# A change to a kernel

A Trainium2 kernel in Tile. Each change is traced through the code before it is run; then its result is given, and at the end why.

## The inputs

From the reference program:

~~~python
D_MODEL = 1024
BATCH = 1
SEQ = 1024
DEPTH = 1
CHUNK = 64
Q_BLOCK = 128
D_A = D_MODEL // 2
HEAD_A = 64
H_A = D_A // HEAD_A
DECAY_RANK = 64
AAA_RANK = 64
D_B = D_MODEL // 2
HEAD_B = 64
H_B = D_B // HEAD_B
RWKV_COLS = 4 * D_A + DECAY_RANK + AAA_RANK
FOX_COLS = 4 * D_B + H_B
GATE_COLS = 2 * D_MODEL
IN_COLS = RWKV_COLS + FOX_COLS + GATE_COLS
RMS_EPS = 1e-6
LNX_EPS = 64e-5
kernel_name = 'hybrid_rwkv7_fox_gated_block'
_first_inputs = setup_inputs
_narrow_inputs = setup_inputs
~~~

The reference program's inputs, by name, type and shape:

~~~text
x: float32 [1, 1024, 1024]
norm_g: float32 [1, 1024]
w_in: float32 [1, 1024, 6280]
shift_mu: float32 [1, 2176]
w_lora_up: float32 [1, 64, 512]
w0: float32 [1, 512]
a_lora_up: float32 [1, 64, 512]
a0: float32 [1, 512]
k_k: float32 [1, 512]
k_a: float32 [1, 512]
r_k: float32 [1, 8, 64]
lnx_w: float32 [1, 512]
lnx_b: float32 [1, 512]
f_bias: float32 [1, 8]
q_norm_g: float32 [1, 64]
k_norm_g: float32 [1, 64]
w_out_a: float32 [1, 512, 1024]
w_out_b: float32 [1, 512, 1024]
w_out: float32 [1, 1024, 1024]
final_norm_g: float32 [1024]
~~~

## The kernel

This version passes the check below. Parts that the changes do not touch are left out, as marked.

~~~python
import math
from contextlib import ExitStack, contextmanager, nullcontext
import concourse.bass as bass
import concourse.tile as tile
from concourse import bass_isa, mybir
from concourse._compat import with_exitstack
from concourse.masks import make_identity
F32 = mybir.dt.float32
F32R = mybir.dt.float32r
BF16 = mybir.dt.bfloat16
I32 = mybir.dt.int32
AF = mybir.ActivationFunctionType
ALU = mybir.AluOpType
AX = mybir.AxisListType
PSUM = bass.MemoryType.PSUM
P = 128
S = 1024
D = 1024
KD = D // P
DA = 512
NP = DA // P
C = 64
NCH = S // C
HALF = 512
RMS_EPS = 1e-6
LNX_EPS = 64e-5
KAPPA = math.exp(-0.5)
COL_WD = 1536
COL_RGATE = 1664
COL_FQ = 2176
COL_FK = COL_FQ + 512
COL_FV = COL_FQ + 1024
COL_FGATE = COL_FQ + 1536
COL_FF = COL_FQ + 2048
COL_GA = 4232
COL_GB = 5256
WB = 3
RB = 1
EWB = 4
YWB = 2
XB = 2
VB = 3
CBB = 1
XNB = 2
PRB = 3
QNB = 1
QKFIRST = True
LATER = 1000000
PLACE = {
    "pw0_0": 179, "pw0_1": 294, "pw1_0": 398, "pw1_1": 502,
}
PACE = 0.3
PHPOOL = True
APACE = 0
APACE0 = 0.0
RTAGS = ["pj", "pj", "y"]
FTAGS = ["pj", "pj", "aux"]
TTAGS = ["pj", "misc", "aux", "pj", "misc", "late", "xus"]
PQTAG = ["late", "xus"]
SCTAGS = ["misc"]
YB = 2
NORMPOOL = (0,)
HSPLIT = 1
HDVE = 0
LSPLIT = 4
PACE0 = 0.0
WA1 = 0
MGB = 3
NQEARLY = True
ATTFIRST = True
T1B = 3
RFILL = [5, 5, 3, 3]
FPRE = [1, 0, 0, 2]
FFILL = [1, 2, 2, 0]
def rsqrt_newton(nc, y, x, t):
    nc.vector.tensor_scalar(t.bitcast(I32), x.bitcast(I32), 1, None, op0=ALU.arith_shift_right)
    nc.vector.tensor_scalar(
        y.bitcast(I32), t.bitcast(I32), -1.0, float(0x5F3759DF), op0=ALU.mult, op1=ALU.add
    )
    for _ in range(3):
        nc.vector.tensor_mul(t, y, y)
        nc.vector.scalar_tensor_tensor(t, t, -0.5, x, op0=ALU.mult, op1=ALU.mult)
        nc.vector.scalar_tensor_tensor(y, t, 1.5, y, op0=ALU.add, op1=ALU.mult)
# ... lines 84 to 90 left out
):
# ... lines 92 to 94 left out
    cpool = ctx.enter_context(tc.tile_pool(name="cpool", bufs=1))
    wpool = ctx.enter_context(tc.tile_pool(name="wpool", bufs=2))
    opool = ctx.enter_context(tc.tile_pool(name="opool", bufs=1))
    dp = ctx.enter_context(tc.tile_pool(name="dp", bufs=2, space=bass.MemoryType.DRAM))
    pp = ctx.enter_context(tc.tile_pool(name="pp", bufs=1, space=PSUM))
    bulk_tags = ["pj"]
    def ps_pj(name):
        tag = bulk_tags.pop(0)
        bulk_tags.append(tag)
        return pp.tile([P, HALF], F32, tag=tag, name=name, bufs=2 if tag in ("pj", "misc") else 1)
    def ps_aux(name):
        return pp.tile([P, HALF], F32, tag="aux", name=name, bufs=1)
    def ps_misc(name, tag="misc"):
        return pp.tile([P, HALF], F32, tag=tag, name=name, bufs=2 if tag == "misc" else 1)
    @contextmanager
    def order(offset):
        tc.cur_priority += offset
        yield
        tc.cur_priority -= offset
    bulk = [0, 0]
    @contextmanager
    def bulky():
        with order(LATER):
            bulk[0] = tc.cur_priority
            yield
            bulk[1] = tc.cur_priority
    @contextmanager
    def among(f):
        if f is None:
            yield
            return
        back, here = tc.cur_priority, int(bulk[0] + f * (bulk[1] - bulk[0]))
        tc.cur_priority = here
        yield
        tc.cur_priority += back - here
    hpool = ctx.enter_context(tc.tile_pool(name="hpool", bufs=1, side="right"))
    hTH = hpool.tile([P, KD, S], F32R, tag="hTH", name="hTH")
    hTL = hpool.tile([P, KD, S], F32R, tag="hTL", name="hTL")
    xctx = ctx.enter_context(ExitStack())
    xpool = xctx.enter_context(tc.tile_pool(name="xpool", bufs=1))
    xts = [xpool.tile([P, D], F32, tag=f"xt{b}", name=f"xt{b}") for b in range(8)]
    for b in range(4):
        nc.sync.dma_start(xts[b], x2[b * P : (b + 1) * P, :])
    ident = cpool.tile([P, P], F32, tag="ident", name="ident")
    make_identity(nc, ident)
    rows = xpool.tile([P, P], F32, tag="rows", name="rows")
    nc.vector.memset(rows, 0.0)
    off = {}
    n_rows = 0
    def add_rows(name, src, eng=nc.gpsimd):
        nonlocal n_rows
        n = src.shape[0]
        off[name] = n_rows
        eng.dma_start(rows[n_rows : n_rows + n, : src.shape[1]], src)
        n_rows += n
    def by128(v):
        return v.rearrange("(a b) -> a b", b=P)
    grow = xpool.tile([KD, P], F32, tag="grow", name="grow")
    nc.scalar.dma_start(grow, by128(norm_g[0]))
    gcol = cpool.tile([P, KD], F32, tag="gcol", name="gcol")
    pg = ps_misc("pg")
    nc.tensor.transpose(pg[:, :KD], grow, ident[:KD, :KD])
    nc.vector.tensor_copy(gcol, pg[:, :KD])
    add_rows("mu", by128(shift_mu[0]), nc.scalar)
    add_rows("w0", by128(w0[0]), nc.scalar)
# ... lines 160 to 170 left out
    held = []
    def split_w(wH, wL, w):
        before = held[-WB] if len(held) >= WB else None
        with tc.issue_after(before.ins) if before is not None else nullcontext():
            nc.scalar.copy(wH, w)
        for j in range(LSPLIT):
            k = slice(j * w.shape[1] // LSPLIT, (j + 1) * w.shape[1] // LSPLIT)
            nc.gpsimd.tensor_sub(wL[:, k], w[:, k], wH[:, k])
        held.append(None)
    def emptied(ins, n=1):
        for j in range(n):
            held[-1 - j] = ins
    def load_w(src, nk, name):
        wH = wpool.tile([P, KD, P], F32R, tag="wH", name=f"wH_{name}", bufs=WB)[:, :nk, :]
        wL = wpool.tile([P, KD, P], F32R, tag="wL", name=f"wL_{name}", bufs=WB)[:, :nk, :]
        w = wpool.tile([P, KD, P], F32, tag="w", name=f"w_{name}", bufs=RB)[:, :nk, :]
        nc.sync.dma_start(w, src.rearrange("(k p) c -> p k c", p=P))
        split_w(wH, wL, w)
        return wH, wL
    def load_w2(src, name):
        wH = wpool.tile([P, 4, 2 * P], F32R, tag="wH", name=f"wH_{name}", bufs=WB)
        wL = wpool.tile([P, 4, 2 * P], F32R, tag="wL", name=f"wL_{name}", bufs=WB)
        w = wpool.tile([P, 4, 2 * P], F32, tag="w", name=f"w_{name}", bufs=RB)
        nc.sync.dma_start(w, src.rearrange("(k p) c -> p k c", p=P))
        split_w(wH, wL, w)
        return [(wH[:, :, j * P : (j + 1) * P], wL[:, :, j * P : (j + 1) * P]) for j in range(2)]
    w_first = {"wa": load_w(w_in2[:, COL_WD : COL_WD + P], KD, "wa")}
    for b in range(4, 8):
        nc.sync.dma_start(xts[b], x2[b * P : (b + 1) * P, :])
    w_first["k0"] = load_w(w_in2[:, 4 * P : 5 * P], KD, "k0")
    HD_ = D // 2
    for n in range(2):
        ss = xpool.tile([P, 4, 4], F32, tag="ss", name=f"ss{n}", bufs=2)
        for j in range(4):
            xt = xts[4 * n + j]
            sq = xpool.tile([P, D], F32, tag=f"sq{j % 2}", name=f"sq{n}_{j}")
            nc.scalar.activation(sq[:, :HD_], xt[:, :HD_], AF.Square, accum_out=ss[:, 0, j : j + 1])
            nc.vector.tensor_tensor_reduce(
                sq[:, HD_:], xt[:, HD_:], xt[:, HD_:], 1.0, 0.0, ALU.mult, ALU.add, ss[:, 1, j : j + 1]
            )
        nc.vector.tensor_add(ss[:, 1], ss[:, 0], ss[:, 1])
        nc.vector.tensor_scalar(ss[:, 0], ss[:, 1], 1.0 / D, RMS_EPS, op0=ALU.mult, op1=ALU.add)
        rsqrt_newton(nc, ss[:, 2], ss[:, 0], ss[:, 3])
        for j in range(4):
            xt, r = xts[4 * n + j], ss[:, 2, j : j + 1]
            if j % 2:
                scaled = nc.scalar.activation(xt, xt, AF.Copy, scale=r)
            else:
                nc.vector.tensor_scalar(xt, xt, r, None, op0=ALU.mult)
    def transposed(n, ks):
        for k in ks:
            ph = ps_misc(f"ph{n}_{k}", ("misc", "aux", "misc", "late", "misc", "xus", "misc", "y")[k])
            for j in range(4):
                nc.tensor.transpose(ph[:, j * P : (j + 1) * P], xts[4 * n + j][:, k * P : (k + 1) * P], ident)
            hs = slice(n * HALF, (n + 1) * HALF)
            nc.scalar.activation(hTH[:, k, hs], ph, AF.Copy, scale=gcol[:, k : k + 1])
            nc.vector.scalar_tensor_tensor(
                hTL[:, k, hs], ph, gcol[:, k : k + 1], hTH[:, k, hs], op0=ALU.mult, op1=ALU.subtract
            )
    transposed(0, range(3))
    col = cpool.tile([P, P], F32, tag="col", name="col")
    pc = ps_misc("pc")
    nc.tensor.transpose(pc[:, :P], rows, ident)
    nc.vector.tensor_copy(col, pc[:, :P])
    def cs(name, j=0, n=1):
        return col[:, off[name] + j : off[name] + j + n]
    doff = {}
    n_d = n_rows
    def derive(name, src, m, a, n):
        nonlocal n_d
        doff[name] = n_d
        nc.vector.tensor_scalar(col[:, n_d : n_d + n], src, m, a, op0=ALU.mult, op1=ALU.add)
        n_d += n
    def dc(name, j=0):
        return col[:, doff[name] + j : doff[name] + j + 1]
    derive("om", cs("mu", 0, 17), -1.0, 1.0, 17)
    derive("gmu", cs("mu", 13, 4), 0.5, 0.0, 4)
    derive("gom", cs("mu", 13, 4), -0.5, 0.5, 4)
    derive("hw0", cs("w0", 0, 4), 0.5, 0.0, 4)
    derive("ha0", cs("a0", 0, 4), 0.5, 0.0, 4)
    derive("nkk", cs("kk", 0, 4), -1.0, 0.0, 4)
    derive("hkk", cs("kk", 0, 4), 0.5, 0.0, 4)
    derive("hka", cs("ka", 0, 4), 0.5, 0.0, 4)
    derive("oka", cs("ka", 0, 4), -0.5, 1.0, 4)
    gqk = cpool.tile([P, 1], F32, tag="gqk", name="gqk")
    nc.vector.scalar_tensor_tensor(gqk, cs("qg"), -0.125, cs("kg"), op0=ALU.mult, op1=ALU.mult)
    transposed(0, range(3, KD))
    transposed(1, range(KD))
    xctx.close()
    laid_ = []
    def laid(ins):
        laid_.append(ins.ins)
    def not_before(first, name):
        if name not in PLACE:
            return
        for ins in first:
            tc.add_manual_dep(
                ins, laid_[PLACE[name]].name,
                mybir.DependencyInfo(mybir.DependencyClass.NoSync, mybir.DependencyReason.DATA),
                reason="not_before",
            )
    def project(ps, wH, wL, rH, rL, n, nk=KD):
        ts_ = slice(n * HALF, (n + 1) * HALF)
        for k in range(nk):
            nc.tensor.matmul(ps, wH[:, k, :], rH[:, k, ts_], start=(k == 0), stop=False)
            nc.tensor.matmul(ps, wH[:, k, :], rL[:, k, ts_], start=False, stop=False)
            laid(nc.tensor.matmul(ps, wL[:, k, :], rH[:, k, ts_], start=False, stop=(k == nk - 1)))
    yab = dp.tile([8, P, S], F32, tag="yab", name="yab", bufs=1)
    gab = dp.tile([24, P, S], F32, tag="gab", name="gab", bufs=1)
    HS = [slice(0, HALF), slice(HALF, S)]
    A, B = slice(0, 64), slice(64, 128)
    mixpool = []
    def mix(ct, dst, name, gate=False, then=None):
        with tc.issue_after(scaled.ins) if name == "r0" else nullcontext():
            wH, wL = w_first[name] if name in w_first else load_w(w_in2[:, ct * P : (ct + 1) * P], KD, name)
        mu = dc("gmu", ct - 13) if gate else cs("mu", ct)
        om = dc("gom", ct - 13) if gate else dc("om", ct)
        last = zcol
        for n in range(2):
            ps = ps_pj(f"ps_{name}{n}")
            with order(WA1 if name == "wa" and n else 0):
                project(ps, wH, wL, hTH, hTL, n)
            t1 = mixpool[0].tile([P, HALF], F32, tag="t1", name=f"t1_{name}{n}", bufs=T1B)
            e = nc.scalar.activation(t1, ps, AF.Copy, scale=om)
            if n == 1 and name not in w_first:
                emptied(e)
            o = dst(n)
            nc.vector.scalar_tensor_tensor(
                o[:, 1:], ps[:, : HALF - 1], mu, t1[:, 1:], op0=ALU.mult, op1=ALU.add
            )
            nc.vector.scalar_tensor_tensor(o[:, 0:1], last, mu, t1[:, 0:1], op0=ALU.mult, op1=ALU.add)
            if n == 0:
                last = mixpool[0].tile([P, 1], F32, tag="last", name=f"last_{name}", bufs=2)
                nc.vector.tensor_copy(last, ps[:, HALF - 1 : HALF])
            if then is not None:
                then(n, o)
    zcol = cpool.tile([P, 1], F32, tag="zcol", name="zcol")
    nc.vector.memset(zcol, 0.0)
    def gate_tile(j):
        def new(n):
            return opool.tile([P, HALF], F32, tag="gt", name=f"gt{j}_{n}", bufs=1)
        def store(n, t):
            nc.scalar.dma_start(gab[j, :, HS[n]], t)
        if 16 <= j < 20:
            def silu(n, t):
                th = mixpool[0].tile([P, HALF], F32, tag="t1", name=f"gth{j}_{n}", bufs=T1B)
                nc.scalar.activation(th, t, AF.Tanh)
                nc.vector.scalar_tensor_tensor(t, th, 1.0, t, op0=ALU.add, op1=ALU.mult)
                store(n, t)
            mix(13 + j - 16, new, f"gg{j}", gate=True, then=silu)
            return
        c0 = COL_GA + j * P if j < 16 else COL_FGATE + (j - 20) * P
        wH, wL = load_w(w_in2[:, c0 : c0 + P], KD, f"gg{j}")
        for n in range(2):
            ps = ps_pj(f"ps_gg{j}_{n}")
            project(ps, wH, wL, hTH, hTL, n)
            t = new(n)
            e = nc.scalar.activation(t, ps, AF.Tanh, scale=0.5)
            if n == 1:
                emptied(e)
# ... lines 331 to 334 left out
    def fill(n, off=LATER):
        with order(off):
            for _ in range(n):
                if gates:
                    gate_tile(gates.pop(0))
    UC = NCH // 2
    HB = 32
    epc, rpc = ctx.enter_context(ExitStack()), ctx.enter_context(ExitStack())
    ep = epc.enter_context(tc.tile_pool(name="ep", bufs=1, side="right"))
    qp = ctx.enter_context(tc.tile_pool(name="qp", bufs=1))
    rp = rpc.enter_context(tc.tile_pool(name="rp", bufs=1))
    mixpool.append(ep)
    mask = rp.tile([P, P], F32, tag="mask", name="mask")
    nc.gpsimd.memset(mask, 1.0)
# ... lines 349 to 355 left out
    d0 = ep.tile([P, UC, C + 1], BF16, tag="d0", name="d0")
    nc.gpsimd.memset(d0, 1.0)
    nc.gpsimd.memset(d0[:, :, 0:1], 0.0)
    def ew(name):
        return ep.tile([P, UC * (C + 1)], F32, tag="ew", name=name, bufs=EWB)
    def pad(t):
        return t.rearrange("p (c t) -> p c t", t=C + 1)
    def flat(t):
        return t[:, :HALF]
    def ch(t):
        return t[:, :HALF].rearrange("p (c t) -> p c t", t=C)
    def bc(t, n, m):
        return t.unsqueeze(2).broadcast_to([P, n, m])
    lraw = ew("lraw")[:, :DA]
    nc.gpsimd.dma_start(lraw[A], w_lora_up[0])
    nc.gpsimd.dma_start(lraw[B], a_lora_up[0])
    lw = qp.tile([P, 4, DA], F32R, tag="Q", name="lw")
    lup, llo = ({q: lw[:, 2 * k + j, :] for j, q in enumerate("wa")} for k in range(2))
    lin2 = rp.tile([P, 2, S], F32R, tag="AR", name="lin2")
    lin = {q: lin2[:, j, :] for j, q in enumerate("wa")}
    for q, own, other in (("w", A, B), ("a", B, A)):
        nc.scalar.copy(lup[q][own], lraw[own])
        nc.scalar.copy(lup[q][other], lraw[own])
        nc.gpsimd.memset(llo[q][other].bitcast(F32), 0.0)
        nc.gpsimd.tensor_sub(llo[q][own], lraw[own], lup[q][own])
    def split_in(n, t):
        nc.scalar.activation(t[A], t[A], AF.Tanh)
        for q, own, other in (("w", A, B), ("a", B, A)):
            nc.scalar.copy(lin[q][own, HS[n]], t[own])
            nc.vector.tensor_sub(lin[q][other, HS[n]], t[own], lin[q][own, HS[n]])
    mix(12, lambda n: flat(ew(f"wa{n}")), "wa", then=split_in)
    lod = dp.tile([2, NP, P, S], F32, tag="lod", name="lod", bufs=1)
    xd = dp.tile([3, NP, P, S], F32, tag="xd", name="xd", bufs=1)
    def stage(name):
        return ep.tile([P, HALF], F32, tag="t1", name=name, bufs=T1B)
    def lora(p):
        for n in range(2):
            for j, (q, bias) in enumerate((("w", "hw0"), ("a", "ha0"))):
                pl = ps_misc(f"pl_{q}{p}_{n}")
                ps_ = slice(p * P, (p + 1) * P)
                nc.tensor.matmul(pl, lup[q][:, ps_], lin[q][:, HS[n]], start=True, stop=False)
                nc.tensor.matmul(pl, llo[q][:, ps_], lin[q][:, HS[n]], start=False, stop=True)
                t = stage(f"th{q}{p}_{n}")
                nc.scalar.activation(t, pl, AF.Tanh, bias=dc(bias, p), scale=0.5)
                nc.sync.dma_start(lod[j, p, :, HS[n]], t)
    def proj_rkv(p):
        for j, (key, ct) in enumerate((("k", 4 + p), ("r", p), ("v", 8 + p))):
            mix(
                ct, lambda n, k=key: stage(f"{k}x{p}_{n}"), f"{key}{p}",
                then=lambda n, t, j=j: nc.scalar.dma_start(xd[j, p, :, HS[n]], t),
            )
    Tb = rp.tile([P, UC, 2, P], F32, tag="Tb", name="Tb")
    nc.gpsimd.memset(Tb, 0.0)
    def prep(pp_, n):
        u = f"{pp_}_{n}"
        kx = [ep.tile([P, HALF], F32, tag="kx", name=f"kx{u}_{e}", bufs=2) for e in range(2)]
        rx = [ep.tile([P, HALF], F32, tag="rx", name=f"rx{u}_{e}", bufs=2) for e in range(2)]
        vx = ep.tile([P, UC, 2, C], F32, tag="vx", name=f"vx{u}")
        for e in range(2):
            nc.sync.dma_start(kx[e], xd[0, 2 * pp_ + e, :, HS[n]])
            nc.sync.dma_start(rx[e], xd[1, 2 * pp_ + e, :, HS[n]])
            nc.sync.dma_start(vx[:, :, e], ch(xd[2, 2 * pp_ + e, :, HS[n]]))
        lnw = rp.tile([P, P], F32, tag="lnw", name=f"lnw{u}")
        for e, q in ((0, A), (1, B)):
            p = 2 * pp_ + e
            nc.gpsimd.dma_start(lnw[q], lnx_w[:, p * P : (p + 1) * P].broadcast_to([64, P]))
        AR = rp.tile([P, 2, UC, P], F32, tag="AR", name=f"AR{u}")
        Q = qp.tile([P, 2, 2, UC, C], F32, tag="Q", name=f"Q{u}")
        QL = rp.tile([P, 2, 2, UC, C], F32, tag="QL", name=f"QL{u}")
        BKt = rp.tile([P, 2, UC, P], F32, tag="BKt", name=f"BKt{u}")
        SV = rp.tile([P, 2, UC, P], F32, tag="SV", name=f"SV{u}")
        AK = rp.tile([P, UC, P], F32, tag="AK", name=f"AK{u}")
        WC = rp.tile([P, 2, UC], F32, tag="WC", name=f"WC{u}", bufs=2)
        bV = rp.tile([P, UC, P], F32, tag="bV", name=f"bV{u}")
        def tokens(src, g, name):
            ps = ps_misc(name)
            for j in range(4):
                c = 4 * g + j
                nc.tensor.transpose(ps[:, j * P : (j + 1) * P], src[:, c].rearrange("p e t -> p (e t)"), ident)
            return ps
        sq = ep.tile([P, UC, 2, C], F32, tag="prod", name=f"sq{u}")
        for e in range(2):
            nc.scalar.activation(sq[:, :, e], ch(kx[e]), AF.Square, scale=cs("kk", 2 * pp_ + e))
        s2 = rp.tile([P, UC, 2], F32, tag="s2", name=f"s2_{u}")
        s2c = rp.tile([P, UC, 2], F32, tag="s2c", name=f"s2c{u}")
        for g in range(2):
            ps = tokens(sq, g, f"pss{u}_{g}")
            nc.vector.tensor_reduce(
                s2[:, 4 * g : 4 * g + 4].rearrange("p c h -> p (c h)"), ch(ps), axis=AX.X, op=ALU.add
# ... lines 445 to 447 left out
        bo = ep.tile([P, UC, 2, C], F32, tag="prod", name=f"bo{u}")
        late_sc = []
        for e in range(2):
            p, w = 2 * pp_ + e, f"{u}_{e}"
            own, other = (slice(0, C), slice(C, P))[:: 1 - 2 * e]
            ta, th = ew(f"ta{w}"), ew(f"th{w}")
            nc.sync.dma_start(flat(th), lod[0, p, :, HS[n]])
            nc.sync.dma_start(flat(ta), lod[1, p, :, HS[n]])
            sg = ew(f"sg{w}")
            nc.vector.memset(pad(sg)[:, :, 0:1], 0.0)
            nc.vector.tensor_scalar(pad(sg)[:, :, 1:], ch(th), 0.5, 0.5, op0=ALU.mult, op1=ALU.add)
            cum = ew(f"cum{w}")
            nc.vector.tensor_tensor_scan(
                cum, d0.rearrange("p c t -> p (c t)"), sg, 0.0, op0=ALU.mult, op1=ALU.add
            )
            E = ew(f"E{w}")
            nc.scalar.activation(E, cum, AF.Exp, scale=-KAPPA)
            Ei = ew(f"Ei{w}")
            nc.scalar.activation(ch(Ei), pad(cum)[:, :, 1:], AF.Exp, scale=KAPPA)
            nc.vector.tensor_copy(WC[:, e], pad(E)[:, :, C])
            BK = ep.tile([P, UC, P], F32, tag="lt", name=f"BK{w}")
            nc.vector.scalar_tensor_tensor(
                AR[:, e, :, own], pad(E)[:, :, 0:C], dc("nkk", p), ch(kx[e]), op0=ALU.mult, op1=ALU.mult
            )
            nc.vector.tensor_mul(AR[:, e, :, other], pad(E)[:, :, 1:], ch(rx[e]))
            bx = ew(f"bx{w}")
            nc.vector.scalar_tensor_tensor(flat(bx), flat(ta), 1.0, kx[e], op0=ALU.add, op1=ALU.mult)
            nc.vector.scalar_tensor_tensor(
                BK[:, :, own], ch(bx), dc("hkk", p), ch(Ei), op0=ALU.mult, op1=ALU.mult
            )
            nc.vector.tensor_scalar(flat(ta), flat(ta), dc("hka", p), dc("oka", p), op0=ALU.mult, op1=ALU.add)
# ... lines 479 to 505 left out
        for e, _, q1, q2 in half:
# ... lines 507 to 512 left out
        NG = 2 * UC
        lt = ep.tile([4 * NG, HB * HB], F32, tag="lt", name=f"lt{u}")
        lt3 = lt.rearrange("p (s t) -> p s t", t=HB)
        ld = dp.tile([2, 2, NG, HB, HB], F32, tag="ld", name=f"ld{u}")
# ... lines 517 to 523 left out
        bon = rp.tile([P, UC, 2], F32, tag="bon", name=f"bon{u}")
# ... lines 525 to 549 left out
        etmp = rp.tile([4 * NG, 2, 256], F32, tag="etmp", name=f"etmp{u}")
# ... lines 551 to 559 left out
        td = dp.tile([2, 2, NG, HB, HB], F32, tag="td", name=f"td{u}")
# ... lines 561 to 567 left out
        TW = rp.tile([P, HALF], F32, tag="TW", name=f"TW{u}").rearrange("p (g t) -> p g t", t=HB)
        for e, _, q1, q2 in half:
# ... lines 570 to 582 left out
        for e, _, q1, q2 in half:
# ... lines 584 to 590 left out
        for e, _, q1, q2 in half:
            nc.scalar.copy(Tg[q1, :, :, q2], pz[q1, :].rearrange("p (h c t) -> p h c t", h=2, t=HB))
        return dict(AR=AR, Q=Q, BKt=BKt, SV=SV, AK=AK, WC=WC, bV=bV, s2c=s2c, lnw=lnw, pw=mms, sc=late_sc, pt=[])
    states = [rp.tile([P, 2, 2, C], F32, tag=f"state{j}", name=f"state{j}") for j in range(2)]
    for t in states:
        nc.gpsimd.memset(t, 0.0)
    def chain(pp_, n, d):
# ... lines 598 to 600 left out
        yv = rp.tile([P, UC, 2, C], F32, tag="yw", name=f"yv{u}", bufs=YWB)
        xw = rp.tile([P, 4, P], F32, tag="xw", name=f"xw{u}")
        for c in range(UC):
# ... lines 604 to 634 left out
            if gc < NCH - 1:
                po = pp.tile([P, HALF], F32, tag="xus", name=f"po{u}_{c}")
# ... lines 637 to 647 left out
            if c % 4 == 3:
                py = pp.tile([P, HALF], F32, tag="misc", name=f"py{u}_{c}", bufs=2).rearrange("p (c h i) -> p c h i", h=2, i=C)
# ... lines 650 to 660 left out
    def norm_out(pp_, n, d, yv):
        u = f"{pp_}_{n}"
        G = 2 * UC
        st = rp.tile([P, 4, G], F32, tag="st", name=f"stat{u}")
# ... lines 665 to 669 left out
        yq = rp.tile([P, G, C], F32, tag="yw", name=f"yq{u}", bufs=YWB)
# ... lines 671 to 675 left out
        nc.vector.tensor_mul(yf, yf, d["lnw"].unsqueeze(1).broadcast_to([P, UC, P]))
        nc.vector.tensor_add(yf, yf, d["bV"])
        yo = rp.tile([P, 2, HALF], F32, tag="yw", name=f"yo{u}", bufs=YWB)
# ... lines 679 to 687 left out
        for e in range(2):
            p = 2 * pp_ + e
            yg = rp.tile([P, HALF], F32, tag="yg", name=f"yg{u}_{e}")
# ... lines 691 to 693 left out
    HD = 64
    QB = 256
    NEG = 1e30
    vparts = {}
    fpa = []
    def open_early():
        epc.close()
        fpa.append(fpac.enter_context(tc.tile_pool(name="fpa", bufs=1, side="right", reuse_waits="tile")))
    fpac = ctx.enter_context(ExitStack())
    fb = cpool.tile([P, 8], F32, tag="fb", name="fb")
    nc.gpsimd.dma_start(fb, f_bias.broadcast_to([P, 8]))
    lf = cpool.tile([P, 8, 8], F32, tag="lf", name="lf")
    cumd = dp.tile([64, P], F32, tag="cumd", name="cumd", bufs=1)
    identb = cpool.tile([P, P], BF16, tag="identb", name="identb")
    nc.vector.tensor_copy(identb, ident)
    cmask = cpool.tile([P, P], BF16, tag="cmask", name="cmask")
# ... lines 710 to 713 left out
    def project_v(cb):
        VC = 264
        KH = KD // 2
        ncol = VC if cb == 0 else 256
        c0 = COL_FV + 256 * cb
        vs_ = []
        for p in (2 * cb, 2 * cb + 1):
            vparts[p] = fpa[0].tile([P, 8, 2, P], F32R, tag="V", name=f"V{p}", bufs=VB)
            vs_.append(vparts[p])
        parts = []
        for kh in range(2):
            rs_ = slice(kh * KH * P, (kh + 1) * KH * P)
            wH = wpool.tile([P, KH, VC], F32R, tag="wH", name=f"wvH{cb}_{kh}", bufs=WB)[:, :, :ncol]
            wL = wpool.tile([P, KH, VC], F32R, tag="wL", name=f"wvL{cb}_{kh}", bufs=WB)[:, :, :ncol]
            w = wpool.tile([P, KH, VC], F32, tag="w", name=f"wv{cb}_{kh}", bufs=RB)[:, :, :ncol]
            nc.sync.dma_start(
                w[:, :, 0:256], w_in2[rs_, c0 : c0 + 256].rearrange("(k p) c -> p k c", p=P)
            )
            if cb == 0:
                nc.sync.dma_start(
                    w[:, :, 256:VC], w_in2[rs_, COL_FF : COL_FF + 8].rearrange("(k p) c -> p k c", p=P)
                )
            split_w(wH, wL, w)
            parts.append((wH, wL))
        for b in range(8):
            bs = slice(b * P, (b + 1) * P)
            pv = ps_pj(f"pfv{cb}_{b}")
            o = pv[:, :ncol]
            for k in range(KD):
                wH, wL = parts[k // KH]
                kk = k % KH
                nc.tensor.matmul(o, hTH[:, k, bs], wH[:, kk, :], start=(k == 0), stop=False)
                nc.tensor.matmul(o, hTH[:, k, bs], wL[:, kk, :], start=False, stop=False)
                laid(nc.tensor.matmul(o, hTL[:, k, bs], wH[:, kk, :], start=False, stop=(k == KD - 1)))
            pvv = pv[:, 0:256].rearrange("p (g h i) -> p g h i", g=2, h=2)
            for g, V in enumerate(vs_):
                e = nc.scalar.copy(V[:, b, :, 0:HD], pvv[:, g])
            if b == 7:
                emptied(e, 2)
            for g, V in enumerate(vs_):
                nc.vector.tensor_sub(V[:, b, :, HD:], pvv[:, g], V[:, b, :, 0:HD])
            if cb == 0:
                nc.vector.tensor_add(lf[:, b, :], pv[:, 256:VC], fb)
    def forget():
        lff = lf.rearrange("p b h -> p (b h)")
        az = fpa[0].tile([P, 64], F32, tag="az", name="az")
# ... lines 760 to 762 left out
        nc.scalar.activation(az, az, AF.Ln, bias=1.0)
        nc.vector.scalar_tensor_tensor(lff, lff, 0.0, az, op0=ALU.min, op1=ALU.subtract)
        tri = fpa[0].tile([P, QB], F32, tag="sq", name="tri", bufs=2)
# ... lines 766 to 773 left out
        run = fpa[0].tile([P, 8, 8], F32, tag="run", name="run")
# ... lines 775 to 781 left out
        cT = fpa[0].tile([P, QB], F32, tag="sq", name="cT", bufs=2)[:64, :P]
        nc.scalar.copy(cT, pct[:64, :P])
        nc.sync.dma_start(cumd, cT)
    def project_qk(p):
        KH = KD // 2
        parts_ = []
        for kh in range(2):
            wH = wpool.tile([P, KH, QB], F32R, tag="wH", name=f"wqkH{p}_{kh}", bufs=WB)
            wL = wpool.tile([P, KH, QB], F32R, tag="wL", name=f"wqkL{p}_{kh}", bufs=WB)
            w = wpool.tile([P, KH, QB], F32, tag="w", name=f"wqk{p}_{kh}", bufs=RB)
# ... lines 792 to 801 left out
        for n in range(2):
            xt = fpa[0].tile([P, 4, QB], F32, tag="xn", name=f"xn{p}_{n}", bufs=2)
            rs = fpa[0].tile([P, 3, 16], F32, tag="rs", name=f"rs{p}_{n}", bufs=2)
            for b in range(4):
# ... lines 806 to 814 left out
                sq = fpa[0].tile([P, QB], F32, tag="sq", name=f"sq{p}_{n}_{b}", bufs=2)
# ... lines 816 to 826 left out
    def norm_qk(p, xn, rr):
        KA = (rp if p % 2 else qp).tile([P, 2, S], F32R, tag=("Q", "AR")[p % 2], name=f"KA{p}")
        QA = rp.tile([P, 2, S], F32R, tag=("QL", "BKt")[p % 2], name=f"QA{p}")
        qlo = dp.tile([P, S], F32, tag="qlo", name=f"qlo{p}", bufs=2)
        cb = [rp.tile([P, S], F32, tag=("AK", "bV")[h], name=f"cb{p}_{h}") for h in range(2)]
# ... lines 832 to 834 left out
        for n in range(2):
            xg = xn[n].rearrange("p b (g i) -> p (b g) i", i=HD)
            (nc.gpsimd if n in NORMPOOL else nc.vector).tensor_mul(xg, xg, rr[n].unsqueeze(2).broadcast_to([P, 16, HD]))
            for c, key in ((1, "k"), (0, "q")):
# ... lines 839 to 845 left out
                if key == "q":
                    ql = rp.tile([P, HALF], F32R, tag=("TW", "etmp")[n], name=f"ql{p}_{n}")
# ... lines 848 to 861 left out
    def attend(p, KA, QA, qlo, cb):
        for i in range(4):
            nb = 2 * i + 2
            QZ = rp.tile([P, 2, QB], F32R, tag=("yg", "xw")[i % 2], name=f"QZ{p}_{i}")
# ... lines 866 to 869 left out
            yo = rp.tile([P, QB], F32, tag="state0", name=f"yo{p}_{i}")
            yg = rp.tile([P, QB], F32, tag="state1", name=f"yg{p}_{i}")
            nc.sync.dma_start(yg, gab[20 + p, :, i * QB : (i + 1) * QB])
            for h, q in ((0, A), (1, B)):
                u = f"{p}_{i}_{h}"
                probs = []
                pr2 = rp.tile([P, 2, S], F32, tag=("SV", "Tb")[h], name=f"pr{u}")
                for e in range(2):
                    qs = slice((2 * i + e) * P, (2 * i + e + 1) * P)
                    pr = pr2[:, e]
                    mm = rp.tile([P, 4], F32, tag="mm", name=f"mm{u}_{e}", bufs=4)
# ... lines 881 to 907 left out
                po = pp.tile([P, HALF], F32, tag="y", name=f"po{u}")[:, :QB]
                for kg in range(nb // 2):
                    pt = pp.tile([P, HALF], F32, tag="xus" if kg % 2 else "late", name=f"pt{u}_{kg}")
# ... lines 911 to 915 left out
                    PHL = rp.tile([P, 2, 2, QB], F32R, tag="yw", name=f"PHL{u}_{kg}", bufs=YWB)
                    PH, PL = PHL[:, 0], PHL[:, 1]
# ... lines 918 to 930 left out
                    with among(APACE0 + APACE * done / 20 if APACE else None):
                        for j in range(2):
                            kb = 2 * kg + j
                            V = vparts[p][:, kb, h, :]
                            nc.tensor.matmul(po, V, PH[:, j, :], start=(kb == 0), stop=False)
                            nc.tensor.matmul(po, V, PL[:, j, :], start=False, stop=(kb == nb - 1))
                nc.scalar.mul(yo[q], po[B], 0.5)
                nc.vector.scalar_tensor_tensor(yo[q], po[A], 0.5, yo[q], op0=ALU.mult, op1=ALU.add)
# ... lines 939 to 941 left out
    def ring():
        if not rings:
            t = qp.tile([P, 4, HALF], F32, tag="Q", name="ring")
            rings.extend(t[:, j] for j in range(4))
        rings.append(rings.pop(0))
        return rings[-1]
    def parts(j, n, yH, yL):
        t = ring()
        nc.sync.dma_start(t, yab[j, :, HS[n]])
        nc.scalar.copy(yH[:, j % 4, HS[n]], t)
        nc.vector.tensor_sub(yL[:, j % 4, HS[n]], t, yH[:, j % 4, HS[n]])
    def wo_part(wo, i, k, t):
        nc.sync.dma_start(t, w_out[0][k * P : (k + 1) * P, i * HALF : (i + 1) * HALF])
        nc.scalar.copy(wo[:, 0, k, :], t)
        nc.gpsimd.tensor_sub(wo[:, 1, k, :], t, wo[:, 0, k, :])
    def merge():
        fpac.close()
        rpc.close()
        mp = ctx.enter_context(tc.tile_pool(name="mp", bufs=1, reuse_waits="tile"))
        m = hpool.tile([P, KD, S], F32, tag="hTH", name="m")
        ya = hpool.tile([P, 2, 4, S], F32R, tag="hTL", name="ya")
        mH = mp.tile([P, KD, S], F32R, tag="mH", name="mH")
        mL = mp.tile([P, KD, S], F32R, tag="mL", name="mL")
        wo = [hpool.tile([P, 2, KD, HALF], F32R, tag=f"hT{'LH'[i]}", name=f"wo{i}") for i in range(2)]
        with tc.tile_pool(name="yp", bufs=1, side="right", reuse_waits="tile") as yp:
            yb = yp.tile([P, 2, 4, S], F32R, tag="yb", name="yb")
            def side(w, y, j0, key, c, then):
                if c % 2 == 0:
                    side.ws = load_w2(w[0][:, c * P : (c + 2) * P], f"o{key}{c}")
                wH, wL = side.ws[c % 2]
                for n in range(2):
                    g = ring()
                    nc.sync.dma_start(g, gab[2 * j0 + c, :, HS[n]])
                    ps = ps_pj(f"pm{key}{c}_{n}")
                    project(ps, wH, wL, y[:, 0], y[:, 1], n, nk=4)
                    then(c, n, g, ps)
            def then_a(c, n, g, ps):
                nc.vector.scalar_tensor_tensor(m[:, c, HS[n]], g, 1.0, ps, op0=ALU.add, op1=ALU.mult)
            def then_b(c, n, g, ps):
                nc.vector.scalar_tensor_tensor(g, g, 1.0, ps, op0=ALU.add, op1=ALU.mult)
                nc.vector.tensor_add(g, g, m[:, c, HS[n]])
                nc.scalar.mul(mH[:, c, HS[n]], g, 0.5)
                nc.vector.scalar_tensor_tensor(
                    mL[:, c, HS[n]], g, 0.5, mH[:, c, HS[n]], op0=ALU.mult, op1=ALU.subtract
                )
            for n in range(2):
                for j in range(4):
                    parts(j, n, ya[:, 0], ya[:, 1])
            for c in range(KD):
                side(w_out_a, ya, 0, "a", c, then_a)
                if YB <= c < YB + 4:
                    for n in range(2):
                        parts(c + 4 - YB, n, yb[:, 0], yb[:, 1])
            for c in range(KD):
                side(w_out_b, yb, 4, "b", c, then_b)
                wo_part(wo[0], 0, c, ring())
        for k in range(KD):
            wo_part(wo[1], 1, k, ring())
        return mH, mL, [(w[:, 0], w[:, 1]) for w in wo]
    units = [(p, n) for p in range(2) for n in range(2)]
    bulk_tags[:] = RTAGS
    for p in range(2):
        proj_rkv(p)
        if p == 0:
            for p_ in range(NP):
                lora(p_)
    for i, (p, n) in enumerate(units):
        d = prep(p, n)
        if i + 1 == len(units):
            open_early()
        with bulky():
            if i == 0:
                proj_rkv(2)
                proj_rkv(3)
            fill(RFILL[i], 0)
            if i + 1 == len(units):
                project_v(0)
                forget()
                qk = project_qk(0)
        not_before(d["pw"], f"pw{p}_{n}")
        not_before(d["sc"], f"sc{p}_{n}")
        if i:
            not_before(before["pt"], "pt%d_%d" % units[i - 1])
        before = d
        with order(-LATER):
            yv = chain(p, n, d)
        with order(LATER // 2 if i + 1 < len(units) else -LATER):
            norm_out(p, n, d, yv)
    bulk_tags[:] = FTAGS
    qk = norm_qk(0, *qk)
    def bulk_fox(p, nxt):
        with bulky():
            fill(FPRE[p], 0)
            if p < 3:
                nxt = project_qk(p + 1)
            if p < 3 and NQEARLY:
                nxt = norm_qk(p + 1, *nxt)
            fill(FFILL[p], 0)
            if p < 3 and not NQEARLY:
                nxt = norm_qk(p + 1, *nxt)
        if p == 1 and ATTFIRST:
            with order(LATER):
                project_v(1)
        return nxt
    for p in range(4):
        if not ATTFIRST:
            nxt = bulk_fox(p, None)
        with order(-LATER):
            attend(p, *qk)
        if ATTFIRST:
            nxt = bulk_fox(p, None)
        qk = nxt
        if p == 0 and not ATTFIRST:
            with order(LATER):
                project_v(1)
    bulk_tags[:] = TTAGS
    tc.cur_priority += LATER
    mH, mL, wos = merge()
    zp = ctx.enter_context(tc.tile_pool(name="zp", bufs=1, side="right", reuse_waits="tile"))
    fg = zp.tile([P, D], F32, tag="fg", name="fg")
    nc.scalar.dma_start(fg, final_norm_g.unsqueeze(0).broadcast_to([P, D]))
    res = zp.tile([P, 8, HALF], F32, tag="res", name="res")
    ssz = zp.tile([P, 8, 6], F32, tag="ssz", name="ssz")
    for i, (oH, oL) in enumerate(wos):
        cols = slice(i * HALF, (i + 1) * HALF)
        for b in range(8):
            bs = slice(b * P, (b + 1) * P)
            z = [ssz[:, b, j : j + 1] for j in range(6)]
            xt = zp.tile([P, HALF], F32, tag="xz", name=f"xz{i}_{b}", bufs=2)
            nc.sync.dma_start(xt, x2[bs, cols])
            w = HALF // 2 if (i, b) == (1, 7) else HALF
            for e in range(HALF // w):
                c = slice(e * w, (e + 1) * w)
                ps = ps_pj(f"pz{i}_{b}_{e}")
                ps = ps[:, :w]
                for k in range(KD):
                    nc.tensor.matmul(ps, mH[:, k, bs], oH[:, k, c], start=(k == 0), stop=False)
                    nc.tensor.matmul(ps, mH[:, k, bs], oL[:, k, c], start=False, stop=False)
                    nc.tensor.matmul(ps, mL[:, k, bs], oH[:, k, c], start=False, stop=(k == KD - 1))
                nc.vector.tensor_add(xt[:, c], ps, xt[:, c])
                sq = zp.tile([P, HALF], F32, tag="sqz", name=f"sqz{i}_{b}_{e}", bufs=2)
                nc.scalar.activation(sq[:, :w], xt[:, c], AF.Square, accum_out=z[1])
                so_far = RMS_EPS if i == 0 and e == 0 else z[0]
                nc.vector.tensor_scalar(z[0], z[1], 1.0 / D, so_far, op0=ALU.mult, op1=ALU.add)
            if i == 0:
                nc.gpsimd.tensor_mul(res[:, b, :], xt, fg[:, cols])
                continue
            rsqrt_newton(nc, z[2], z[0], z[3])
            ot = zp.tile([P, D], F32, tag="ot", name=f"ot{b}", bufs=2)
            nc.scalar.activation(ot[:, :HALF], res[:, b, :], AF.Copy, scale=z[2])
            nc.sync.dma_start(out[0, bs, :HALF], ot[:, :HALF])
            nc.vector.scalar_tensor_tensor(ot[:, cols], xt, z[2], fg[:, cols], op0=ALU.mult, op1=ALU.mult)
            nc.scalar.dma_start(out[0, bs, cols], ot[:, cols])
_INS = [
    "x", "norm_g", "w_in", "shift_mu", "w_lora_up", "w0", "a_lora_up", "a0", "k_k", "k_a", "r_k",
    "lnx_w", "lnx_b", "f_bias", "q_norm_g", "k_norm_g", "w_out_a", "w_out_b", "w_out", "final_norm_g",
]
_OUTS = [((1, 1024, 1024), "float32")]
def kernel(**inputs):
    import numpy as _np
    import concourse.bacc as _bacc
    import concourse.tile as _tile
    from concourse import mybir as _mybir
    from concourse.bass_utils import run_bass_kernel_spmd as _run
    nc = _bacc.Bacc("TRN2", target_bir_lowering=False, num_devices=1)
    arrays, args = {}, []
    for name in _INS:
        a = _np.ascontiguousarray(inputs[name])
        arrays[f"in_{name}_dram"] = a
        args.append(nc.dram_tensor(f"in_{name}_dram", a.shape, _mybir.dt.from_np(a.dtype), kind="ExternalInput").ap())
    for i, (shape, dtype) in enumerate(_OUTS):
        dt = _mybir.dt.from_np(_np.dtype(dtype))
        args.append(nc.dram_tensor(f"out_{i}_dram", shape, dt, kind="ExternalOutput").ap())
    with _tile.TileContext(nc) as tc:
        kernel_body(tc, *args)
    r = _run(nc, [arrays], core_ids=[0])
    return r.results[0]["out_0_dram"]
~~~

## The check

Each version is built for the chip and then run in the instruction-level simulator with its race detector on. The run must end, and the outputs must be finite and agree with the reference within bounds. A version can fail by a data race, a semaphore race, a deadlock, NaN or inf, wrong values, a read of memory that it has not written, or a refusal by the build. The simulator fills memory that was never written with NaN and refuses most reads of bytes that still belong to an earlier tile. Tile gives a tile its slot at its first write; tiles of one tag take their slots in the order in which the code first writes them, while other ready work may be reordered; a deadlock over slots is found when the kernel is built.

## Change 1, to the kernel above

~~~diff
--- before.py
+++ after.py
@@ -47,7 +47,7 @@
 QKFIRST = True
 LATER = 1000000
 PLACE = {
-    "pw0_0": 179, "pw0_1": 294, "pw1_0": 398, "pw1_1": 502,
+    "pw0_0": 187, "pw0_1": 302, "pw1_0": 406, "pw1_1": 510,
 }
 PACE = 0.3
 PHPOOL = True
@@ -64,7 +64,7 @@
 HDVE = 0
 LSPLIT = 4
 PACE0 = 0.0
-WA1 = 0
+LORA = (2, 2)
 MGB = 3
 NQEARLY = True
 ATTFIRST = True
@@ -199,11 +199,14 @@
         nc.sync.dma_start(xts[b], x2[b * P : (b + 1) * P, :])
     w_first["k0"] = load_w(w_in2[:, 4 * P : 5 * P], KD, "k0")
     HD_ = D // 2
-    for n in range(2):
-        ss = xpool.tile([P, 4, 4], F32, tag="ss", name=f"ss{n}", bufs=2)
-        for j in range(4):
-            xt = xts[4 * n + j]
-            sq = xpool.tile([P, D], F32, tag=f"sq{j % 2}", name=f"sq{n}_{j}")
+    GROUPS = ((0, 2), (2, 4), (4, 8))
+    PHTAGS = ["misc", "aux", "misc", "late", "misc", "xus"]
+    def normed(b0, b1):
+        nb = b1 - b0
+        ss = xpool.tile([P, 4, 4], F32, tag="ss", name=f"ss{b0}", bufs=3)[:, :, :nb]
+        for j in range(nb):
+            xt = xts[b0 + j]
+            sq = xpool.tile([P, D], F32, tag=f"sq{j % 2}", name=f"sq{b0}_{j}")
             nc.scalar.activation(sq[:, :HD_], xt[:, :HD_], AF.Square, accum_out=ss[:, 0, j : j + 1])
             nc.vector.tensor_tensor_reduce(
                 sq[:, HD_:], xt[:, HD_:], xt[:, HD_:], 1.0, 0.0, ALU.mult, ALU.add, ss[:, 1, j : j + 1]
@@ -211,23 +214,30 @@
         nc.vector.tensor_add(ss[:, 1], ss[:, 0], ss[:, 1])
         nc.vector.tensor_scalar(ss[:, 0], ss[:, 1], 1.0 / D, RMS_EPS, op0=ALU.mult, op1=ALU.add)
         rsqrt_newton(nc, ss[:, 2], ss[:, 0], ss[:, 3])
-        for j in range(4):
-            xt, r = xts[4 * n + j], ss[:, 2, j : j + 1]
+        for j in range(nb):
+            xt, r = xts[b0 + j], ss[:, 2, j : j + 1]
             if j % 2:
-                scaled = nc.scalar.activation(xt, xt, AF.Copy, scale=r)
+                last = nc.scalar.activation(xt, xt, AF.Copy, scale=r)
             else:
                 nc.vector.tensor_scalar(xt, xt, r, None, op0=ALU.mult)
-    def transposed(n, ks):
+        return last
+    def transposed(b0, b1, ks):
+        w = (b1 - b0) * P
         for k in ks:
-            ph = ps_misc(f"ph{n}_{k}", ("misc", "aux", "misc", "late", "misc", "xus", "misc", "y")[k])
-            for j in range(4):
-                nc.tensor.transpose(ph[:, j * P : (j + 1) * P], xts[4 * n + j][:, k * P : (k + 1) * P], ident)
-            hs = slice(n * HALF, (n + 1) * HALF)
-            nc.scalar.activation(hTH[:, k, hs], ph, AF.Copy, scale=gcol[:, k : k + 1])
+            tag = PHTAGS.pop(0)
+            PHTAGS.append(tag)
+            ph = ps_misc(f"ph{b0}_{k}", tag)
+            for j in range(b1 - b0):
+                nc.tensor.transpose(ph[:, j * P : (j + 1) * P], xts[b0 + j][:, k * P : (k + 1) * P], ident)
+            hs = slice(b0 * P, b1 * P)
+            nc.scalar.activation(hTH[:, k, hs], ph[:, :w], AF.Copy, scale=gcol[:, k : k + 1])
             nc.vector.scalar_tensor_tensor(
-                hTL[:, k, hs], ph, gcol[:, k : k + 1], hTH[:, k, hs], op0=ALU.mult, op1=ALU.subtract
-            )
-    transposed(0, range(3))
+                hTL[:, k, hs], ph[:, :w], gcol[:, k : k + 1], hTH[:, k, hs], op0=ALU.mult, op1=ALU.subtract
+            )
+    normed(*GROUPS[0])
+    transposed(*GROUPS[0], range(KD))
+    normed(*GROUPS[1])
+    transposed(*GROUPS[1], range(KD))
     col = cpool.tile([P, P], F32, tag="col", name="col")
     pc = ps_misc("pc")
     nc.tensor.transpose(pc[:, :P], rows, ident)
@@ -254,27 +264,37 @@
     derive("oka", cs("ka", 0, 4), -0.5, 1.0, 4)
     gqk = cpool.tile([P, 1], F32, tag="gqk", name="gqk")
     nc.vector.scalar_tensor_tensor(gqk, cs("qg"), -0.125, cs("kg"), op0=ALU.mult, op1=ALU.mult)
-    transposed(0, range(3, KD))
-    transposed(1, range(KD))
+    scaled = normed(*GROUPS[2])
+    transposed(*GROUPS[2], range(KD))
     xctx.close()
-    laid_ = []
-    def laid(ins):
+    laid_, cols_, pins = [], [], []
+    def laid(ins, cols=HALF):
         laid_.append(ins.ins)
+        cols_.append(cols)
     def not_before(first, name):
-        if name not in PLACE:
-            return
-        for ins in first:
-            tc.add_manual_dep(
-                ins, laid_[PLACE[name]].name,
-                mybir.DependencyInfo(mybir.DependencyClass.NoSync, mybir.DependencyReason.DATA),
-                reason="not_before",
-            )
-    def project(ps, wH, wL, rH, rL, n, nk=KD):
-        ts_ = slice(n * HALF, (n + 1) * HALF)
-        for k in range(nk):
-            nc.tensor.matmul(ps, wH[:, k, :], rH[:, k, ts_], start=(k == 0), stop=False)
-            nc.tensor.matmul(ps, wH[:, k, :], rL[:, k, ts_], start=False, stop=False)
-            laid(nc.tensor.matmul(ps, wL[:, k, :], rH[:, k, ts_], start=False, stop=(k == nk - 1)))
+        if name in PLACE:
+            pins.append((first, PLACE[name], 0))
+    def place_all():
+        for first, j, cols in pins:
+            while cols > 0 and j + 1 < len(laid_):
+                cols -= cols_[j]
+                j += 1
+            for ins in first:
+                tc.add_manual_dep(
+                    ins, laid_[j].name,
+                    mybir.DependencyInfo(mybir.DependencyClass.NoSync, mybir.DependencyReason.DATA),
+                    reason="not_before",
+                )
+    def project(ps, wH, wL, rH, rL, n, nk=KD, pieces=1):
+        w = HALF // pieces
+        first = []
+        for e in range(pieces):
+            o, ts_ = ps[:, e * w : (e + 1) * w], slice(n * HALF + e * w, n * HALF + (e + 1) * w)
+            for k in range(nk):
+                first.append(nc.tensor.matmul(o, wH[:, k, :], rH[:, k, ts_], start=(k == 0), stop=False))
+                nc.tensor.matmul(o, wH[:, k, :], rL[:, k, ts_], start=False, stop=False)
+                laid(nc.tensor.matmul(o, wL[:, k, :], rH[:, k, ts_], start=False, stop=(k == nk - 1)), w)
+        return first[0].ins
     yab = dp.tile([8, P, S], F32, tag="yab", name="yab", bufs=1)
     gab = dp.tile([24, P, S], F32, tag="gab", name="gab", bufs=1)
     HS = [slice(0, HALF), slice(HALF, S)]
@@ -288,8 +308,9 @@
         last = zcol
         for n in range(2):
             ps = ps_pj(f"ps_{name}{n}")
-            with order(WA1 if name == "wa" and n else 0):
-                project(ps, wH, wL, hTH, hTL, n)
+            first = project(ps, wH, wL, hTH, hTL, n, pieces=2 if name == "wa" and n == 0 else 1)
+            if name == "wa" and n:
+                pins.append(([first], len(laid_) + KD - 1, 0))
             t1 = mixpool[0].tile([P, HALF], F32, tag="t1", name=f"t1_{name}{n}", bufs=T1B)
             e = nc.scalar.activation(t1, ps, AF.Copy, scale=om)
             if n == 1 and name not in w_first:
@@ -388,21 +409,27 @@
     xd = dp.tile([3, NP, P, S], F32, tag="xd", name="xd", bufs=1)
     def stage(name):
         return ep.tile([P, HALF], F32, tag="t1", name=name, bufs=T1B)
-    def lora(p):
-        for n in range(2):
-            for j, (q, bias) in enumerate((("w", "hw0"), ("a", "ha0"))):
-                pl = ps_misc(f"pl_{q}{p}_{n}")
-                ps_ = slice(p * P, (p + 1) * P)
-                nc.tensor.matmul(pl, lup[q][:, ps_], lin[q][:, HS[n]], start=True, stop=False)
-                nc.tensor.matmul(pl, llo[q][:, ps_], lin[q][:, HS[n]], start=False, stop=True)
-                t = stage(f"th{q}{p}_{n}")
-                nc.scalar.activation(t, pl, AF.Tanh, bias=dc(bias, p), scale=0.5)
-                nc.sync.dma_start(lod[j, p, :, HS[n]], t)
-    def proj_rkv(p):
+    def lora(p, n, j):
+        q, bias = (("w", "hw0"), ("a", "ha0"))[j]
+        pl = ps_misc(f"pl_{q}{p}_{n}")
+        ps_ = slice(p * P, (p + 1) * P)
+        first = nc.tensor.matmul(pl, lup[q][:, ps_], lin[q][:, HS[n]], start=True, stop=False)
+        nc.tensor.matmul(pl, llo[q][:, ps_], lin[q][:, HS[n]], start=False, stop=True)
+        t = stage(f"th{q}{p}_{n}")
+        nc.scalar.activation(t, pl, AF.Tanh, bias=dc(bias, p), scale=0.5)
+        nc.sync.dma_start(lod[j, p, :, HS[n]], t)
+        return first.ins
+    todo = [(p, n, j) for p in range(NP) for n in range(2) for j in range(2)]
+    def proj_rkv(p, lora_each=0):
+        def then(n, t, j):
+            nc.scalar.dma_start(xd[j, p, :, HS[n]], t)
+            for i in range(lora_each):
+                if todo:
+                    pins.append(([lora(*todo.pop(0))], len(laid_) - 1, (i + 1) * KD * HALF // (lora_each + 1)))
         for j, (key, ct) in enumerate((("k", 4 + p), ("r", p), ("v", 8 + p))):
             mix(
                 ct, lambda n, k=key: stage(f"{k}x{p}_{n}"), f"{key}{p}",
-                then=lambda n, t, j=j: nc.scalar.dma_start(xd[j, p, :, HS[n]], t),
+                then=lambda n, t, j=j: then(n, t, j),
             )
     Tb = rp.tile([P, UC, 2, P], F32, tag="Tb", name="Tb")
     nc.gpsimd.memset(Tb, 0.0)
@@ -1000,11 +1027,8 @@
         return mH, mL, [(w[:, 0], w[:, 1]) for w in wo]
     units = [(p, n) for p in range(2) for n in range(2)]
     bulk_tags[:] = RTAGS
-    for p in range(2):
-        proj_rkv(p)
-        if p == 0:
-            for p_ in range(NP):
-                lora(p_)
+    proj_rkv(0, LORA[0])
+    proj_rkv(1, LORA[1])
     for i, (p, n) in enumerate(units):
         d = prep(p, n)
         if i + 1 == len(units):
@@ -1056,6 +1080,7 @@
                 project_v(1)
     bulk_tags[:] = TTAGS
     tc.cur_priority += LATER
+    place_all()
     mH, mL, wos = merge()
     zp = ctx.enter_context(tc.tile_pool(name="zp", bufs=1, side="right", reuse_waits="tile"))
     fg = zp.tile([P, D], F32, tag="fg", name="fg")
~~~

### Trace

1. The hunks, in order.
- `PLACE`: each index grows by 8.
- `WA1` goes and `LORA = (2, 2)` comes.
- Norm: `normed(b0, b1)` over groups (0,2), (2,4), (4,8); tag `ss` gets bufs=3, tags `sq0`/`sq1` stay.
- `transposed(b0, b1, ks)`: PSUM tags rotate through `PHTAGS`; the written slices of `hTH`/`hTL` are `b0*P : b1*P`.
- `scaled` becomes the result of the third `normed`; group 2 now follows the `col`/`derive` work.
- `laid`, `not_before`, `place_all`: pins are collected and applied late, with a column count.
- `project`: optional `pieces`, and it returns its first matmul.
- `mix`: `wa` n=0 in two pieces; `wa` n=1 pinned (PSUM tag `pj`).
- `lora`: one (p, n, j) per call, issued from `then` inside `proj_rkv`, pinned (tags `misc`, `t1`).
- Calls: `proj_rkv(0, 2)`, `proj_rkv(1, 2)`; `place_all()` just before `merge()`.

2. Norm groups. For (0,2), nb=2: `ss[:, :, :2]`, and `ss[:, 2]` is [P,2] with unit step, so the bitcasts in `rsqrt_newton` keep 4-byte elements. j=0 scales on VectorE, j=1 on ScalarE, so `last` is bound. For (4,8), j=3 binds `last`, and `scaled.ins` exists before `mix("r0")`. Blocks 0 to 7 are each normalised once. `ss` grows by one 64-byte buffer, which is small. Closed.

3. Transposes. Group 0 writes `ph[:, 0:256]` and reads `ph[:, :256]`; group 2 writes and reads all 512. Columns 0-255, 256-511 and 512-1023 of `hTH`/`hTL` are all covered for k=0..7. `gcol` is copied before any of them. Tag counts stay: pj 2, misc 2, aux 1, late 1, xus 1, y 1, eight banks. `pc` takes a misc slot between groups, and every earlier misc tile has its readers before it. `xctx.close()` still follows the last read of `xts`. Closed.

4. The two pieces of `wa` n=0. Piece 0 writes `ps[:, 0:256]` with start at k=0; piece 1 starts again in the same bank. Does the second start damage the first sum? The Trainium skill's PSUM page says `first_mm` clears the bits of the whole bank and not the data. Piece 0 has had its k=7 stop matmul before piece 1 in program order, and Tile keeps two TensorE accesses to one bank in queue order. Matmuls start and complete in program order. The sums survive. `w`=256, and the reads are tokens 0-255 then 256-511, which match the columns. Closed.

5. The constants. `wa` n=0 now appends 16 entries to `laid_` where it appended 8, so every later index moves by 8: 179 to 187, 294 to 302, 398 to 406, 502 to 510. They agree with the diff. For these pins `cols` is 0, so `place_all` leaves j unchanged. Closed.

6. The `wa` n=1 pin. `pins.append(([first], len(laid_) + KD - 1, 0))` runs after that project. Entries so far: 16 from n=0, 8 from n=1, so `len(laid_)` is 24 and the index is 31. The next call of `project` is in `proj_rkv(0, LORA[0])`: key `k`, ct 4, name `k0`, n=0. It appends indices 24 to 31. So index 31 is the k=7 stop matmul of `ps_k00`.
`add_manual_dep(ins, laid_[j].name, ...)` under the reason `not_before` makes `ins` follow the named instruction, as the `pw` pins use it. Hence the first matmul of `ps_wa1` must come after the last matmul of `ps_k00`.

7. Which PSUM slots do these tiles use? `bulk_tags` is `["pj"]` when `mix(12, ...)` runs, so `ps_wa0` and `ps_wa1` both have tag `pj`. Then `bulk_tags[:] = RTAGS`, with `["pj", "pj", "y"]`, and the first `ps_pj` call pops `pj` for `ps_k00`; `ps_k01` is `pj` and `ps_r00` is `y`. The first three `pj` tiles in code order are therefore wa0, wa1, k00, with bufs=2.

8. Can `ps_k00` be written before `ps_wa1`? A tile gets its slot at its first write, and tiles of one tag are first written in code order. The first write of `ps_k00` therefore comes after the first write of `ps_wa1`. The first write of `ps_wa1` is the start matmul at n=1, k=0, with `pieces=1`; `project` returns `first[0].ins`, exactly that instruction. The pin puts it after `laid_[31]`, which belongs to `ps_k00`.
The circle is: wa1 first matmul, after k00 last matmul, after k00 first matmul (same accumulation), after wa1 first matmul (order of tag `pj`).

9. Does anything break the circle? The second slot does not help, because the constraint is the order of first writes, whatever number of slots is free. The earlier form was only `order(WA1 ...)` with WA1=0, a priority offset of zero, and no edge. The late `place_all()` still records the edge before the context exits, when scheduling is done. `LORA` pins do not alter indices, since `lora` calls no `laid`. The NoSync class means no semaphore is emitted, but it still orders the scheduler, as the `pw` pins rely on. Nothing printed changes the tag of `ps_k00`. The circle stands.

10. The `lora` pins. After `k0` n=0 `len(laid_)` is 32, so the base is 31; i=0 asks for 8*512//3 = 1365 columns, i.e. three entries of 512, index 34, and i=1 asks for 2730, six entries, index 37. Both lie in `k0` n=1. The `th` stage tiles (tag `t1`) precede `t1_k01` in code; the `k01` matmuls need no `t1` tile of their own, so no further circle appears here. A middle trip, (0,1,0), follows `k0` n=1 and reads `lin` half 1, which `split_in` for n=1 writes. 16 loras at two per half-projection finish after 8 of the 12 halves, so all of `lod` is written in code before `prep`. `lup`/`llo` and `lin2` are last used before `Q` and `AR` are reused. Closed.

11. Left-out lines, such as those of gate_tile and chain, do not bear on the pin or on the first three `pj` tiles.

12. Weighing: norm, transposes, two-piece accumulation and lora all close. The pin on `wa` n=1 against index 31 contradicts the first-write order of tag `pj` on every schedule, and it is met when the kernel is scheduled, before any value can be wrong. The forecast is a deadlock over slots found by the build.

Verdict before the run: it deadlocks (chance of passing: 7 in 100).

### Result

The version deadlocked.

~~~text
DeadlockException: Deadlock detected!
Tile w_k1_793 (needed by I-794, InstDMACopy from kernel.py::187) is waiting for a slot of tag 'w' of pool 'wpool' (bufs=1); all of that tag's slots are held by w_v0_696.
Tile wH_v0_694 (needed by I-698, InstTensorCopy from kernel.py::175) is waiting for a slot of tag 'wH' of pool 'wpool' (bufs=3); all of that tag's slots are held by wH_k0_124, wH_r0_597, wH_wa_111.
Tile lnw0_1_2525 (needed by I-2526, InstDMACopy from kernel.py::448) is waiting for a slot of tag 'lnw' of pool 'rp' (bufs=1); all of that tag's slots are held by lnw0_0_1045.
If the tiles on a line above must be live at the same time, raise bufs= for their tag or give some of them another tag.
  line 1140, in kernel: with _tile.TileContext(nc) as tc:
~~~

## Trying a fix

Steps 7 and 8 found this: `ps_wa1` is pinned behind `laid_[31]`, yet precedes `ps_k00` in tag `pj`. Hence `wH_wa` and `wH_k0` stay held, `wH_v0` gets no slot, `w_v0` stays held and `w_k1` waits. A repair must take `ps_wa1` out of `pj`.

~~~diff
--- before.py
+++ after.py
@@ -308,5 +308,5 @@
         last = zcol
         for n in range(2):
-            ps = ps_pj(f"ps_{name}{n}")
+            ps = ps_misc(f"ps_{name}{n}", "y") if name == "wa" and n else ps_pj(f"ps_{name}{n}")
             first = project(ps, wH, wL, hTH, hTL, n, pieces=2 if name == "wa" and n == 0 else 1)
             if name == "wa" and n:
~~~

With `ps_wa1` in `y`, `pj` starts wa0, k00, k01, so `ps_k00` can finish before the pinned matmul. `PHTAGS` never uses `y`; its next printed tile is `ps_r00`, which waits only for the reads of `ps_wa1`. The count stays at eight banks. Tag `t1` still takes wa1 before k00, but the k00 matmuls need no `t1` tile. The main risk is a second circle among the `lora` pins that the first one hid. Chance of passing: 86 in 100.

The patched version passed the check.

The run confirms that the move of `ps_wa1` to tag `y` is enough for the build and the check; the patched version was not run on a chip. The patch cures the fault for the check and keeps the pin. It gives up a little freedom: `ps_r00` now has to wait for the reads of `ps_wa1`. The sentence above that a repair must take `ps_wa1` out of `pj` is too strong: dropping the pin would also break the circle, at the price of the intended delay. The forecast's feared second circle among the `lora` pins did not appear.

## Why change 1 failed

The rule that decides the case is the check's own: tiles of one tag are first written in the order in which the code writes them, so a free second slot does not let `ps_k00` pass `ps_wa1`. Before the change, `order(WA1 ...)` with `WA1 = 0` added no edge, and `ps_wa1` was written in code order. Naming a later instruction is not itself fatal: `pw0_0` names an instruction in projections that the code creates after its own `prep`, and both the kernel above and the patched version have such a pin and pass. The message names no `pj` tile, so the PSUM link is read from the printed code; the patched run, which changes only that tag, bears it out.

On a chip. The build stops while the instructions are being ordered, so no program exists and nothing reaches a chip.

The trace in hindsight. Steps 6 to 8 decided it, with the index arithmetic of step 6 and the slot order of step 7. The patched version keeps the pin, the two pieces, the norm groups, the `lora` pins and the shifted `PLACE`, and passes. That agrees with the closings of steps 2 to 5 and 10 under the check, although no run tested those hunks one by one. It also shows that the pin's target was harmful only through the shared tag.

To carry over. When a change pins an instruction that first writes a tile behind an instruction created later, check whether that later one, or anything it must wait for, works on a later tile of the same tag; code order of first writes then closes a circle, however many slots the tag has.
